# A change to a kernel

A Trainium2 kernel in Tile. Each change is traced through the code before it is run; then its result is given, and at the end why.

## The inputs

From the reference program:

~~~python
D_MODEL = 1024
BATCH = 1
SEQ = 1024
DEPTH = 1
MEM_LEN = 256
MIX_W = 512
N_BRANCH = 3
S5_GROUP_CH = 16
S5_GROUPS = MIX_W // S5_GROUP_CH
S5_STATE = 64
GLA_HEADS = 4
GLA_DK = 64
GLA_DV = 128
GLA_GATE_RANK = 16
GLA_TAU = 16.0
GLA_CHUNK = 64
ATT_GROUPS = ((128, 1), (512, 4), (2048, 16))
ATT_HEADS_PER_GROUP = 4
N_ATT_HEADS = ATT_HEADS_PER_GROUP * len(ATT_GROUPS)
ATT_HEAD_DIM = MIX_W // ATT_HEADS_PER_GROUP
ATT_BLOCK = 128
ALIBI_MAX_EXP = 8.0
X_HEADS = 4
X_HEAD_DIM = D_MODEL // X_HEADS
D_FF = 4 * D_MODEL
RMS_EPS = 1e-6
PROJ_WIDTHS = (MIX_W,
               GLA_HEADS * GLA_DK,
               GLA_HEADS * GLA_DK,
               GLA_HEADS * GLA_DV,
               GLA_GATE_RANK,
               GLA_HEADS * GLA_DV,
               N_ATT_HEADS * ATT_HEAD_DIM,
               N_ATT_HEADS * ATT_HEAD_DIM,
               N_ATT_HEADS * ATT_HEAD_DIM,
               N_BRANCH * D_MODEL)
D_IN = sum(PROJ_WIDTHS)
~~~

The reference program's inputs, by name, type and shape:

~~~text
x: float32 [1, 1024, 1024]
mem: float32 [1, 256, 1024]
g_mix: float32 [1, 1024]
w_in: float32 [1, 1024, 9744]
s5_a_re: float32 [1, 32, 64]
s5_a_im: float32 [1, 32, 64]
s5_log_step: float32 [1, 32]
s5_b_re: float32 [1, 32, 64, 16]
s5_b_im: float32 [1, 32, 64, 16]
s5_c_re: float32 [1, 32, 16, 64]
s5_c_im: float32 [1, 32, 16, 64]
s5_d: float32 [1, 512]
w_glu: float32 [1, 512, 512]
b_glu: float32 [1, 512]
w_gla_gate: float32 [1, 16, 256]
b_gla_gate: float32 [1, 256]
g_gla_out: float32 [1, 128]
w_branch: float32 [1, 3, 512, 1024]
w_out: float32 [1, 1024, 1024]
g_mem: float32 [1024]
g_cross: float32 [1, 1024]
w_xq: float32 [1, 1024, 1024]
w_xkv: float32 [1, 1024, 2048]
w_xo: float32 [1, 1024, 1024]
g_mlp: float32 [1, 1024]
w_up: float32 [1, 1024, 4096]
w_down: float32 [1, 4096, 1024]
g_final: float32 [1024]
~~~

## The kernel

This version passes the check below. Parts that the changes do not touch are left out, as marked.

~~~python
import math
from contextlib import ExitStack
import numpy as np
import concourse.bass as bass
import concourse.tile as tile
from concourse import mybir
F32 = mybir.dt.float32
F32R = mybir.dt.float32r
U8 = mybir.dt.uint8
AF = mybir.ActivationFunctionType
ALU = mybir.AluOpType
AX = mybir.AxisListType
PSUM = bass.MemoryType.PSUM
DRAM = bass.MemoryType.DRAM
P = 128
D = 1024
SEQ = 1024
NT = SEQ // P
KD = D // P
# ... lines 20 to 26 left out
NCH = SEQ // L5
# ... lines 28 to 30 left out
GV_AT = 1
DEF2 = 4
LOOK = 3
A_S, A_2, A_K, B_K, M_K, H0_S, E_K = 2, 1, 6, 1, 4, 4, 7
OUT = (NT, P, KD, P)
NWAIT = 2
S5_SAVED = {"GTr": [4, 128], "GTi": [4, 128], "CLr": [576], "CLi": [576], "Tz": [8, 128], "ctab": [516], "stab": [516]}
# ... lines 38 to 44 stand in the diff
GLA_LV = (0, 2, 4, 6)
GLA_OUT = (0, 2, 4, 5, 7, 9)
GLA_O1 = 4
GLA_PER = 16
GATES_EARLY = [(1, j) for j in range(4)] + [(0, j) for j in range(4)] + [(2, 0)]
class Sides:
    def __init__(self):
        self.live = []
    def add(self, gen, rate):
        s = [gen, rate, 0.0]
        self.live.append(s)
        return s
    def tick(self, w=1.0):
        for s in list(self.live):
            s[2] += s[1] * w
            while s[2] >= 1.0 and s in self.live:
                s[2] -= 1.0
                self._step(s)
    def _step(self, s):
        try:
            next(s[0])
        except StopIteration:
            self.live.remove(s)
    def finish(self, s):
        while s in self.live:
            self._step(s)
def body(tc, I, out):
    nc = tc.nc
    PE, V, S, G, SP = nc.tensor, nc.vector, nc.scalar, nc.gpsimd, nc.sync
    es = ExitStack()
    uid = [0]
    def T(pool, shape, tag, dt=F32, bufs=None):
        uid[0] += 1
        return pool.tile(shape, dt, tag=tag, name=f"{tag}_{uid[0]}", bufs=bufs)
    def pool(name, **kw):
        return tc.tile_pool(name=name, bufs=1, **kw)
    def open_pool(name, **kw):
        cm = pool(name, **kw)
        p = cm.__enter__()
        return p, lambda: cm.__exit__(None, None, None)
    cst = es.enter_context(pool("cst"))
    wp = es.enter_context(pool("wp"))
    slot = es.enter_context(pool("slot"))
    ev = es.enter_context(pool("ev"))
    pm = es.enter_context(tc.tile_pool(name="pm", bufs=3, space=PSUM))
    pq = es.enter_context(tc.tile_pool(name="pq", bufs=5, space=PSUM))
    dr = es.enter_context(tc.tile_pool(name="dr", bufs=1, space=DRAM))
    es.enter_context(tc.manual_schedule())
    def mtile(shape):
        return T(pm, shape, "m")
    def qtile(shape):
        return T(pq, shape, "q")
    def tt(eng, o, a, b, op):
        return eng.tensor_tensor(out=o, in0=a, in1=b, op=op)
    def mul(o, a, b, eng=None):
        return tt(eng or V, o, a, b, ALU.mult)
    def add(o, a, b, eng=None):
        return tt(eng or V, o, a, b, ALU.add)
    def sub(o, a, b, eng=None):
        return tt(eng or V, o, a, b, ALU.subtract)
    def ts(o, a, s1, op0, s2=None, op1=None, eng=None):
        kw = {} if op1 is None else dict(op1=op1)
        return (eng or V).tensor_scalar(out=o, in0=a, scalar1=s1, scalar2=s2, op0=op0, **kw)
    def stt(o, a, s, b, op0, op1):
        return V.scalar_tensor_tensor(out=o, in0=a, scalar=s, in1=b, op0=op0, op1=op1)
    def act(o, a, f, **kw):
        return S.activation(o, a, f, **kw)
    def f(ap):
        return ap.bitcast(F32)
    def split(hi, lo, src):
        S.copy(hi, src)
        sub(lo, src, f(hi))
    def mm(o, l, r, start=True, stop=True):
        PE.matmul(o, l, r, start=start, stop=stop)
    npool, close_n = open_pool("n0", side="right")
    xs = []
    def p0_x(t, q):
        x = T(npool, [P, KD, P], "x", bufs=4)
        q.dma_start(x, I["x"][t])
        xs.append(x)
    p0_x(0, SP)
    gv = T(cst, [P, 5, KD], "gv")
    G.dma_start(gv, I["c_g"])
    ident = T(cst, [P, P], "ident")
    S.dma_start(ident, I["c_ident"])
    lmask = T(cst, [P, 7 * 64], "lmask", U8)
    mhalf = T(cst, [P, 16], "mhalf")
    V.memset(mhalf, -0.5)
# ... lines 133 to 138 stand in the diff
    V.memset(hsum, 0.0)
    V.memset(hsum[0:64, 0:1], 1.0)
    V.memset(hsum[64:128, 1:2], 1.0)
    def tr(o, a):
        n = a.shape[0]
        PE.transpose(o, a, ident[:n, :n])
    A_hi = T(slot, [P, KD * SEQ], "A_hi", F32R)
    A_lo = T(slot, [P, KD * SEQ], "A_lo", F32R)
    H = [a.rearrange("p (k n) -> p k n", k=KD) for a in (A_hi, A_lo)]
    H2 = [a.rearrange("p (h k n) -> p h k n", h=2, k=KD) for a in (A_hi, A_lo)]
    sides = Sides()
# ... lines 150 to 157 stand in the diff
    def win(c0, n=256):
        plan(kp(w_in[:, c0:c0 + n]), 0)
    for j in range(2):
        win(C_LR + 264 * j, 264)
    for c in (C_U, C_U + 256, C_GQ, C_GK):
        win(c)
    for i, (n, j) in enumerate(GATES_EARLY):
# ... lines 165 to 168 left out
    plan(kp(I["w_glu"]))
    plan(kp(I["w_branch"][0, :, 0:512]))
    plan(kp(I["w_branch"][1, :, 0:512]))
    for n in (0, 1):
        plan(kp(I["w_branch"][n, :, 512:1024]))
    for ip in range(2):
        for g in range(3):
            c = (4 * g + 2 * ip) * P
            plan([kp(w_in[:, x + c:x + c + P]) for x in (C_AQ, C_AK)], 0)
            win(C_AV + c)
            plan([kp(w_in[:, x + c + P:x + c + 2 * P]) for x in (C_AQ, C_AK)], 0)
    for j in (1, 2, 3):
        win(C_GT + 2 * D + 256 * j)
    for j in range(2):
        plan(kp(I["w_branch"][2, :, 512 * j:512 * (j + 1)]))
    for nm, nb, g in (("w_out", 4, None), ("w_xkv", 8, 1), ("w_xq", 4, 2), ("w_xo", 4, None)):
# ... lines 185 to 195 stand in the diff
            self.i = 0
            self.n_load = 0
# ... lines 198 to 203 stand in the diff
                self.load()
            self.begin(0)
        def load(self):
            i, half = divmod(self.n_load, 2)
# ... lines 208 to 227 stand in the diff
            n = k * c
            for q in range(4):
                self.todo.append((hi[:, q * n // 4:(q + 1) * n // 4], lo[:, q * n // 4:(q + 1) * n // 4], q, n // 4, gains[i], k // 4))
        def tick(self):
            if self.todo:
                hi, lo, q, n, g, nk = self.todo.pop(0)
                raw = self.raw[0][:, q % 2 * n:q % 2 * n + n]
                if g is None:
                    split(hi, lo, raw)
                else:
                    for k in range(nk):
                        c = slice(k * n // nk, (k + 1) * n // nk)
                        gk = gv[:, g, nk * q + k:nk * q + k + 1]
                        act(hi[:, c], raw[:, c], AF.Copy, scale=gk)
                        stt(lo[:, c], raw[:, c], gk, f(hi[:, c]), ALU.mult, ALU.subtract)
# ... lines 243 to 253 stand in the diff
            return [x[:, :k * c].rearrange("p (k c) -> p k c", k=k) for x in (hi, lo)]
    ws = Stream()
    clock = [0.0, 0]
    TICK = 1280.0
    late = []
    def defer(fn, n=1):
        late.append((clock[1] + n, fn))
    def flush():
        while late:
            late.pop(0)[1]()
    def spend(ns):
        clock[0] += ns
        while clock[0] >= TICK:
            clock[0] -= TICK
            clock[1] += 1
            while late and late[0][0] <= clock[1]:
                late.pop(0)[1]()
            if clock[1] % 2 == 0:
                ws.tick()
            sides.tick()
    def gemm(ps, lhs, rhs, K, first=True, last=True):
        for k in range(K):
# ... lines 276 to 278 left out
            for d in rh.shape[1:]:
                n *= d
            ns = max(107.0, n / 2.4)
            mm(ps, lh, rh, start=(first and k == 0), stop=False)
            mm(ps, lh, rl, start=False, stop=False)
            mm(ps, ll, rh, start=False, stop=(last and k == K - 1))
# ... lines 285 to 294 left out
        ps = qtile([P, 16])[:, :len(cols)]
# ... lines 296 to 307 left out
        ps = qtile([P, dg.shape[1]])
# ... lines 309 to 312 left out
        act(sq, x, AF.Square, scale=SCN)
        V.tensor_reduce(out=dst, in_=sq.rearrange("p k n -> p n k"), op=ALU.add, axis=AX.X)
# ... lines 315 to 349 left out
    def r_evac(j, t, ps):
        c0, n = (16, 248) if j == 0 else (0, 264)
        d0 = 0 if j == 0 else 248
# ... lines 353 to 366 left out
    def s5a(p, prm):
        N = 16
        def t_(n=N):
            return T(p, [P, n], f"s5t{uid[0]}")
        are, aim, lst, dD, i32, Br, Bi, Cr, Ci = prm
# ... lines 372 to 381 left out
        act(rho, er, AF.Exp, scale=8.0)
# ... lines 383 to 417 left out
        def cmul(dst, a, b, n):
            d, s1, s2 = slice(*dst), slice(*a), b
# ... lines 420 to 422 left out
            t1, t2 = tmp1[:, :, :n], tmp2[:, :, :n]
# ... lines 424 to 434 left out
        t1 = T(p, [P, N, 16], "wt1")
# ... lines 436 to 452 left out
        for _ in range(3):
# ... lines 454 to 565 left out
        for i, nm in enumerate(("s5_b_re", "s5_b_im", "s5_c_re", "s5_c_im")):
# ... lines 567 to 574 left out
        ps = (mtile if i is None or i % 2 else qtile)([P, 264])
# ... lines 576 to 596 left out
    def roots(pieces, got, need):
        for pi, (a, b) in enumerate(pieces):
# ... lines 599 to 614 left out
    HALVES = [(0, 512), (512, 1024)]
# ... lines 616 to 650 left out
    for _ in lload:
# ... lines 652 to 657 left out
        for _ in range(4 // (NT - NI)):
            ws.tick()
        p1_gemm(t, 1, None)
    def fm(w, evac, rhs, nf=2, nh=2, K=KD, width=512, mid=None):
        for h in range(nh):
            for fi in range(nf):
                if h == 1 and fi == 0 and mid is not None:
                    mid()
                ps = mtile([P, width])
                gemm(ps, both(lambda x, k: w[x][:, k, fi * P:(fi + 1) * P]), both(lambda x, k: rhs(x, k, h)), K)
                evac(fi, h, ps)
    def fmH(w, evac):
        fm(w, evac, lambda x, k, h: H[x][:, k, h * 512:(h + 1) * 512])
    def tm(w, evac, lhs, n=256, K=KD, nt=NT, pre=None):
# ... lines 672 to 677 left out
    def s5b(p, GH):
        got = [{} for _ in range(5)]
        def load(qd, names):
            if qd > 3:
                return
            for n in names:
                if n == "Ug":
                    got[qd][n] = t = T(p, [P, 8, P], n, bufs=2)
                    u = U_d[qd].rearrange("(g c) (s k) -> s c g k", c=16, s=L5)
                    for s in range(L5):
                        SP.dma_start(t[s * 16:(s + 1) * 16], u[s])
                    continue
                t = got[qd][n] = T(p, [P] + S5_SAVED[n], n, bufs=2 if n in ("ctab", "stab") else 1)
                G.dma_start(t, s5_d[n][qd])
# ... lines 692 to 694 left out
        for _ in range(2):
            yield
        for qd in range(4):
# ... lines 698 to 711 left out
            c1, s1 = ctab[:, :, 1:], stab[:, :, 1:]
# ... lines 713 to 731 left out
            c_, s_ = ctab[:, :, 1:NCH], stab[:, :, 1:NCH]
# ... lines 733 to 759 left out
            for q in range(2):
# ... lines 761 to 763 left out
                hi, lo = (g_.rearrange("p (c t) -> p t c", t=L5)[:, 4 * q:4 * q + 4, :] for g_ in gh)
# ... lines 765 to 808 left out
    def gla(p, B, GQ, GK, GV):
# ... lines 810 to 813 left out
        def tpair(tp, base):
            sl = slice(tp * 256, (tp + 1) * 256)
# ... lines 816 to 827 left out
            def e1():
                mul(s["Qe"], s["Qe"], q_)
                act(s["Ke"], s["Ke"], AF.Exp, scale=1.0 / 16)
            def e2():
# ... lines 832 to 834 left out
            def e3():
# ... lines 836 to 889 left out
            def outp(t, o0):
# ... lines 891 to 904 left out
                def ob():
# ... lines 906 to 911 left out
                    st = r["st"] = T(ev, [P, 8], "gst", bufs=2)
# ... lines 913 to 926 left out
                def of():
                    hi = T(ev, [P, 4, P], "e1", F32R, bufs=2)
                    lo = T(ev, [P, 4, P], "e2", F32R, bufs=2)
# ... lines 930 to 939 left out
        ev_list.sort(key=lambda e: (e[0], e[1]))
        now = 0
        for tick, _, fn in ev_list:
# ... lines 943 to 946 left out
    def u_evac(j):
        ub = T(gin, [P, 2, L5, NCH], "GK" if j else "GQ")
        def fn(fi, h, ps):
            ps, rb = (x.rearrange("p (c s) -> p s c", s=L5) for x in (ps, RSB[:, h * 512:(h + 1) * 512]))
            mul(ub[:, fi, :, h * 64:(h + 1) * 64], ps, rb)
            if h:
                SP.dma_start(U_d[2 * j + fi], ub[:, fi].rearrange("p s c -> p (s c)"))
        return fn
    sd_r = sides.add(roots(HALVES[1:], {"in": 9}, 0), 1.0)
    for j in range(2):
        fm(ws.next(), u_evac(j), lambda x, k, h: H[x][:, k, h * 512:(h + 1) * 512],
           mid=(lambda: sides.finish(sd_r)) if j == 0 else None)
    GQ = T(gin, [P, 2, SEQ], "GQ")
    GK = T(gin, [P, 2, SEQ], "GK")
    GV = T(gin, [P, NT, 512], "GV")
    GB = T(gin, [P, 2, SEQ], "B")
    fmH(ws.next(), lambda fi, h, ps: stt(GQ[:, fi, h * 512:(h + 1) * 512], ps, 0.125, RSB[:, h * 512:(h + 1) * 512], ALU.mult, ALU.mult))
    fmH(ws.next(), lambda fi, h, ps: mul(GK[:, fi, h * 512:(h + 1) * 512], ps, RSB[:, h * 512:(h + 1) * 512]))
    def gate_evac(n, j):
        def fn(fi, h, ps):
            o = T(ev, [P, 512], {1: "e1", 2: "e1", 3: "e2"}.get(2 * h + fi, "e3") if (n, j) == (2, 3) else "e3", bufs=2)
            mul(o, ps, RSB[:, h * 512:(h + 1) * 512])
            SP.dma_start(GT_d[n, 2 * j + fi, :, h * 512:(h + 1) * 512], o)
        return fn
    for n, j in GATES_EARLY[:GV_AT]:
        fmH(ws.next(), gate_evac(n, j))
    sides.finish(sd_s5a)
    close_s5a()
    gtp, close_gt = open_pool("gtmp", side="right")
    sd_gla = [sides.add(gla_prep(gtp, GB), RATE["gprep"])] + [sides.add(gla(gtp, GB, GQ, GK, GV), RATE["gla"])]
    for j in range(2):
        tm(ws.next(), lambda t, ps: ts(GV[:, t, 256 * j:256 * (j + 1)], ps, RSC[:, t:t + 1], ALU.mult), lambda x, k, t: H[x][:, k, t * P:(t + 1) * P])
    def p2():
        while any(x in sides.live for x in sd_gla):
            yield
        close_gt()
# ... lines 983 to 989 stand in the diff
        G.dma_start(bgl, I["b_glu"])
        close_s5()
    sd_p2 = sides.add(p2(), 1.0)
# ... lines 993 to 999 stand in the diff
        sl = slice(h * 512, (h + 1) * 512)
        sg = T(ev, [P, 512], "e1", bufs=2)
        act(sg, ps, AF.Sigmoid, bias=bgl[:, fi:fi + 1])
        y = T(ev, [P, 512], "e2", bufs=2)
        add(y, f(GH[0][:, fi, sl]), f(GH[1][:, fi, sl]))
        mul(y, y, sg)
        defer(lambda: split(YA[0][:, fi, sl], YA[1][:, fi, sl], y))
    fm(ws.next(), glu_evac, lambda x, k, h: GH[x][:, k, h * 512:(h + 1) * 512], nf=4, K=4)
    def yb_load():
        for k in range(4):
            for x in range(2):
                G.dma_start(GH[x][:, k, :], YB_d[x][:, k, :])
                yield
    sd_yb = sides.add(yb_load(), RATE["yb"])
    def branches(jobs, lgbuf):
        flush()
        seq = [(job, fi, h) for job in jobs for h in range(2) for fi in range(4)]
        lgs, ms = {}, {}
        def fetch(i):
            if i < len(seq):
                (n, j), fi, h = seq[i][0][:2], *seq[i][1:]
                lgs[i] = lgbuf(i)
                SP.dma_start(lgs[i], GT_d[n, 4 * j + fi, :, h * 512:(h + 1) * 512])
        def fetch_m(i):
            if i < len(seq) and seq[i][0][3] is not None:
# ... lines 1025 to 1028 left out
        for i, ((n, j, Y, src, dst, before), fi, h) in enumerate(seq):
# ... lines 1030 to 1066 left out
    def att(ip, g, h, q, k, v, O, st):
# ... lines 1068 to 1075 left out
        def stA(h, b):
            first = (b % sub_b) == 0
# ... lines 1078 to 1119 left out
        if h == 1:
            ps = qtile([32, P])
            tr(ps, st.rearrange("p h w b -> p (h w b)"))
            s2 = T(apool, [32, P], "s2", bufs=2)
# ... lines 1124 to 1126 left out
    def merge(ip, O):
        Lt = []
        for _ in range(MW):
            yield
        for g in range(3):
            d = DIL[g]
            L = T(opool, [16, 2, P], f"L{g}")
            src = ST_d[ip][g].rearrange("(h w b) n -> h w (b n)", h=2, w=2)
# ... lines 1135 to 1143 left out
        for _ in range(MW):
            yield
        N = [16, P]
        mn = T(opool, N, "mg0")
        nm = [T(opool, N, f"mga{g}") for g in range(3)]
# ... lines 1149 to 1173 left out
        for _ in range(MW):
# ... lines 1175 to 1185 left out
        for _ in range(MW):
            yield
        for u, (h, c) in enumerate(units):
# ... lines 1189 to 1191 left out
            sl = slice(c * 256, (c + 1) * 256)
# ... lines 1193 to 1205 left out
    def v_columns(v, d):
# ... lines 1207 to 1219 left out
        def evac(fi, h, ps):
            e = T(ev, [P, 512], "e3", bufs=2)
            rb = RSB[:, h * 512:(h + 1) * 512]
            mul(e.rearrange("p (r m) -> p r m", r=d), *(x.rearrange("p (m r) -> p r m", r=d) for x in (ps, rb)))
            defer(lambda: turn(fi, h, e), 2)
# ... lines 1225 to 1230 left out
    for ip in range(2):
        Os_prev, Os = Os, []
        for g in range(3):
            d = DIL[g]
            st = T(apool, [P, 2, 2, 8], "st", bufs=2)
            def qk_block(h):
# ... lines 1237 to 1241 left out
                def fn(fi, h, ps):
                    rb = RSB[:, h * 512:(h + 1) * 512]
                    if d == 1:
                        o, i_ = qk[:, fi, h * 512:(h + 1) * 512], ps
                    else:
                        m = 512 // d
                        o = qk[:, fi, :].rearrange("p (r m) -> p r m", r=d)[:, :, h * m:(h + 1) * m]
                        i_, rb = (x.rearrange("p (m r) -> p r m", r=d) for x in (ps, rb))
# ... lines 1250 to 1267 left out
            O = T(o0pool if g == 0 else opool, [P, 2, SEQ], f"O{g}", bufs=2 if g == 0 else 1)
# ... lines 1269 to 1280 left out
    def p4():
        while prev in sides.live:
# ... lines 1283 to 1291 left out
        YC = state["YC"] = [T(yp, [P, 4, SEQ], f"YC{x}", F32R) for x in range(2)]
        for h in range(2):
            for k in range(4):
                sl = slice(h * 512, (h + 1) * 512)
                split(YC[0][:, k, sl], YC[1][:, k, sl], O0s[k // 2][:, k % 2, sl])
# ... lines 1297 to 1299 left out
    sd_mg = sides.add(p4(), RATE["tail"])
    for j in (1, 2, 3):
        fmH(ws.next(), gate_evac(2, j))
    while "YC" not in state:
        sides._step(sd_mg)
    YC, X, close_y, close_x = (state[x] for x in ("YC", "X", "close_y", "close_x"))
    def m_src(j):
        def src(fi, h):
            m = T(ev, [P, 512], f"e{2 - fi % 2}", bufs=2)
            SP.dma_start(m, M1_d[4 * j + fi, :, h * 512:(h + 1) * 512])
            return m
        return src
    def dst2(j):
        def dst(fi, h, ps, lg, m):
            mul(lg, ps, lg)
            add(m, lg, m, eng=G)
            defer(lambda: split(H2[0][:, h, 4 * j + fi, :], H2[1][:, h, 4 * j + fi, :], m), DEF2)
        return dst
    def lg2(i):
        return RSB[:, i % 2 * 512:(i % 2 + 1) * 512] if i % 4 > 1 else T(ev, [P, 512], "e3", bufs=2)
    branches([(2, j, YC, m_src(j), dst2(j), None) for j in range(2)], lg2)
    sides.finish(sd_mg)
    sides.finish(state["sd_x"])
    flush()
    close_y()
    kvpool, close_kv = open_pool("kv")
# ... lines 1326 to 1331 stand in the diff
    RCM = T(mpool, [P, 2], "RCM")
    def mem_norm():
        for t in range(2):
            x = T(mpool, [P, KD, P], "x")
            G.dma_start(x, I["mem"][t])
            yield
            tile_sq(mpool, x, SSM[:, t * P:(t + 1) * P])
# ... lines 1339 to 1345 left out
        S.copy(RSM, spread(dg))
    sd_mem = sides.add(mem_norm(), 0.2)
    def tn(ap):
        return ap.rearrange("p (t n) -> p t n", n=P)
    def residual(a, b, d, ps):
        c = X[:, a // P:b // P, d, :]
        add(c, c, tn(ps))
# ... lines 1353 to 1359 stand in the diff
        for j in range(nb):
            w = ws.next()
            for pi, (a, b) in enumerate(pieces):
                for fi in range(2):
                    if j == 0 and ready is not None:
                        ready(pi, fi)
                    ps = mtile([P, b - a])
                    gemm(ps, both(lambda x, k: w[x][:, k, fi * P:(fi + 1) * P]), both(lambda x, k: rhs(x, k, pi)), KD)
                    residual(a, b, 2 * j + fi, ps)
                last(j - nb + 1, pi)
    def xsplit(got, need):
        for h in range(2):
            for d in range(KD):
                while got["in"] < need(h, d):
                    yield
                c = X[:, 4 * h:4 * h + 4, d, :]
                hi, lo = (tn(x[:, h, d, :]) for x in H2)
                split(hi, lo, c)
                yield
            got["out"] = h + 1
    got1 = {"in": 0, "out": 0}
    sd_n1 = [sides.add(roots(HALVES, got1, 1), RATE["roots"]), sides.add(xsplit(got1, lambda h, d: h + 1), RATE["norm1"])]
    def last_w_out(j, pi):
        if j == 0:
            got1["in"] = pi + 1
    res_gemm(4, HALVES, lambda x, k, pi: H2[x][:, pi, k, :], last_w_out)
    sides.finish(sd_mem)
    for j in range(4):
        fm(ws.next(), lambda fi, h, ps: mul(KT[j // 2][:, 2 * (j % 2) + fi, :], ps, RSM), lambda x, k, h: MT[x][:, k, :], nh=1, width=MEM)
    for j in range(4):
        tm(ws.next(), lambda t, ps: cps(VM[t][:, 256 * j:256 * (j + 1)], ps, RCM[:, t:t + 1]),
           lambda x, k, t: MT[x][:, k, t * P:(t + 1) * P], nt=2)
    close_m()
# ... lines 1393 to 1398 stand in the diff
    cross = {"done": 0}
    def cross_attention():
        units = [(p, h) for p in range(4) for h in range(4)]
        KS = [a[:, :8 * MEM].rearrange("p (k m) -> p k m", k=8) for a in (A_hi, A_lo)]
        VS = [a[:, 8 * MEM:16 * MEM].rearrange("p (t d) -> p t d", t=2) for a in (A_hi, A_lo)]
        qs, sc, pr_, pt_, po_ = {}, {}, {}, {}, {}
        prs = None
        def ksplit(h):
            split(*(x[:, 2 * h:2 * h + 2, :] for x in KS), KT[h // 2][:, 2 * (h % 2):2 * (h % 2) + 2, :])
        def vsplit(n):
            t, c = n % 2, slice(n // 2 * 512, n // 2 * 512 + 512)
            split(*(x[:, t, c] for x in VS), VM[t][:, c])
        def qsplit(u):
# ... lines 1412 to 1415 left out
            hi, lo = t[:, 0], t[:, 1]
            q = QX[p // 2][:, 2 * h:2 * h + 2, p % 2 * 256:(p % 2 + 1) * 256]
            S.copy(hi, q)
            sub(lo, q, f(hi), eng=G)
            qs[u] = (hi, lo)
        def cA(u):
            p, h = units[u]
            qh, ql = qs.pop(u)
            ps = qtile([P, 2, MEM])
            for t in range(2):
                for i in range(2):
                    a = slice(t * P, (t + 1) * P)
                    kh, kl = (x[:, 2 * h + i, :] for x in KS)
                    mm(ps[:, t, :], qh[:, i, a], kh, start=(i == 0), stop=False)
# ... lines 1430 to 1432 left out
        def cS(u):
            ps = sc[u]
            st = T(ev, [P, 4, 2], "cst", bufs=4)
# ... lines 1436 to 1438 left out
        def cE(u):
            ps, st = sc.pop(u)
# ... lines 1441 to 1444 left out
        def cS2(u):
            pr, st = pr_[u]
# ... lines 1447 to 1449 left out
        def cB(u):
            pr, _ = pr_.pop(u)
# ... lines 1452 to 1512 left out
    def begin_cross():
        cross["side"] = sides.add(cross_attention(), RATE["cross"])
    for j in range(4):
        fm(ws.next(), lambda fi, h, ps: mul(QX[h][:, 2 * j + fi, :], ps, RSB[:, h * 512:(h + 1) * 512]),
           lambda x, k, h: H2[x][:, h, k, :], mid=begin_cross if j == 3 else None)
    def ready(pi, fi):
# ... lines 1519 to 1549 stand in the diff
    def fin(a, b, ss, quick):
        n = (b - a) // P
        for _ in range(0 if quick else 3):
            yield
        r4 = T(ev, [P, 4], "rs4", bufs=3)[:, :n]
        root_a(r4, [[x[:, t:t + P] for x in ss] for t in range(0, b - a, P)])
        for _ in range(2):
# ... lines 1557 to 1559 left out
        ps = spread(dg)
        yield
        if quick:
            S.copy(RSB[:, b - P:b], ps[:, b - a - P:])
        for t in range(n):
            for q in range(0, KD, 4):
                c = X[:, a // P + t, q:q + 4, :]
                pool_ = quick and t == n - 1 and q == 4
                rs = RSB[:, b - P:b] if pool_ else ps[:, t * P:(t + 1) * P]
                mul(c, c, rs.unsqueeze(1).to_broadcast([P, 4, P]), eng=G if pool_ else V)
                store(a // P + t, q, 4, (SP, S)[q // 4] if quick else SP)
                yield
    def down(js, pieces, final):
        ac, w = [acts.pop(j) for j in js], [ws.next()]
        for a, b in pieces:
            group = 4 if len(js) > 1 and a == 0 else 1
            for d0 in range(0, KD, group):
                pss = [qtile([P, b - a]) for _ in range(group)]
                for i in range(len(js)):
                    for x in range(group):
                        d = d0 + x
                        gemm(pss[x], both(lambda x, k: w[i][x][:, k, d * P:(d + 1) * P]),
                             both(lambda x, k: ac[i][x][:, k, a:b]), 2, i == 0, i == len(js) - 1)
                        if i < len(w) < len(js):
                            w.append(ws.next(ahead=False))
                for x in range(group):
                    final(a, b, d0 + x, pss[x])
    def to_x(a, b, d, ps):
        c = X[:, a // P:b // P, d, :]
        add(c, c, tn(ps))
    def to_out(a, b, d, ps):
        c = X[:, a // P:b // P, d, :]
        add(c, c, tn(ps))
        q = RSB[:, a:b] if d == 0 else T(ev, [P, 512], "e3", bufs=2)[:, :b - a]
        act(tn(q), c, AF.Square, scale=SCN)
        if 0 < d < KD - 1:
            add(RSB[:, a:b], RSB[:, a:b], q, eng=G)
        act(c, c, AF.Copy, scale=gv[:, 4, d:d + 1])
        if d == KD - 2 and b == SEQ:
            for x in list(sides.live):
                sides.finish(x)
        if d == KD - 1:
            g = fin(a, b, [RSB[:, a:b], q], b == SEQ)
            if b < SEQ:
                sides.add(g, RATE["fin"])
# ... lines 1605 to 1619 stand in the diff
    i = np.arange(P)
    lm = np.zeros((P, 7, 64), np.float32)
    for li, h in enumerate(LEVELS):
        nb = 64 // h
        iq = (np.arange(nb)[:, None] * 2 * h + h + np.arange(h)[None, :]).reshape(-1)
        lm[:, li, :] = ((i[:, None] // (2 * h) == iq[None, :] // (2 * h)) & (i[:, None] % (2 * h) < h))
    slopes = (2.0 ** (-8.0 * np.arange(1, 13, dtype=np.float32) / 12)).astype(np.float32)
# ... lines 1627 to 1642 left out
def _layout(inp):
    a = {k: np.asarray(v) for k, v in inp.items()}
    sq = {k: (v[0] if v.shape[0] == 1 else v) for k, v in a.items()}
# ... lines 1646 to 1653 left out
    sq["b_glu"] = sq["b_glu"].reshape(4, 128).T
    sq["b_gla_gate"] = sq["b_gla_gate"].reshape(2, 128).T
    for k in ("x", "mem"):
        sq[k] = sq[k].reshape(-1, P, KD, P).transpose(0, 3, 2, 1)
    sq["c_g"] = np.stack([sq[k].reshape(KD, P).T for k in ("g_mix", "g_mem", "g_cross", "g_mlp", "g_final")], 1)
    sq.update(_consts())
    return {k: np.ascontiguousarray(v) for k, v in sq.items()}
# ... lines 1661 to 1667 stand in the diff
        args[name] = nc.dram_tensor(f"in_{name}_dram", a.shape, mybir.dt.from_np(a.dtype), kind="ExternalInput").ap()
    out = nc.dram_tensor("out_0_dram", OUT, F32, kind="ExternalOutput").ap()
    with tile.TileContext(nc) as tc:
        body(tc, args, out)
    r = _run(nc, [arrays], core_ids=[0])
    return np.ascontiguousarray(r.results[0]["out_0_dram"].transpose(0, 3, 2, 1)).reshape(1, SEQ, D)
~~~

## The check

Each version is built for the chip and then run in the instruction-level simulator with its race detector on. The run must end, and the outputs must be finite and agree with the reference within bounds. A version can fail by a data race, a semaphore race, a deadlock, NaN or inf, wrong values, a read of memory that it has not written, or a refusal by the build. The simulator fills memory that was never written with NaN and refuses most reads of bytes that still belong to an earlier tile. Tile gives a tile its slot at its first write; tiles of one tag take their slots in the order in which the code first writes them, while other ready work may be reordered; a deadlock over slots is found when the kernel is built.

## Change 1, to the kernel above

~~~diff
--- before.py
+++ after.py
@@ -38,7 +38,7 @@
 MAGIC = 12582912.0
 PI2 = (6.28125, 0.0019350051879882812, 2 * math.pi - 6.28125 - 0.0019350051879882812)
 PI_IN = float(np.nextafter(np.float32(math.pi), np.float32(0)))
-RATE = {"s5prep": 0.5, "s5a": 1.05, "gprep": 0.7, "gla": 1.0, "s5b": 1.0, "att": 0.75, "merge": 0.75, "tail": 1.8, "loadx": 0.1, "cross": 1.9, "cross2": 2.0, "norm1": 0.8, "norm2": 1.8, "roots": 1.0, "fin": 1.6, "yb": 0.8}
+RATE = {"s5prep": 0.5, "s5a": 1.05, "gprep": 0.7, "gla": 1.0, "s5b": 1.0, "att": 0.75, "merge": 0.75, "tail": 1.8, "loadx": 0.1, "cross": 1.9, "cross2": 2.0, "norm1": 0.8, "norm2": 1.8, "roots": 1.0, "fin": 1.6, "yb": 0.8, "combine": 0.6, "combine2": 1.6, "refill": 1.0}
 GLA_PRE = (0, 2, 4, 6, 8)
 GLA_L0 = 4
 GLA_SP = 2
@@ -133,6 +133,8 @@
     act(T(cst, [P, 16], "warm"), mhalf, AF.Sigmoid)
     RSB = T(cst, [P, SEQ], "RSB")
     RSC = T(cst, [P, 8], "RSC")
+    bgl = T(cst, [P, 8], "bgl")[:, 0:4]
+    T(ev, [P, 56], "pad")
     ones = T(cst, [P, P], "ones")
     V.memset(ones, 1.0)
     hsum = T(cst, [P, 2], "hsum")
@@ -150,8 +152,13 @@
     state = {}
     blocks, gains = [], []
     def plan(src, g=None):
-        blocks.append(src if isinstance(src, list) else [src])
+        src = src if isinstance(src, list) else [src]
+        k = src[0].shape[1] // 2
+        blocks.append([[x[:, i * k:(i + 1) * k, :] for x in src] for i in range(2)])
         gains.append(g)
+    def plan7(a, b):
+        blocks.append([[a], [b]])
+        gains.append("seven")
     def kp(ap):
         return ap.rearrange("(k p) c -> p k c", p=P)
     w_in = I["w_in"]
@@ -185,11 +192,16 @@
         for j in range(nb):
             plan(kp(I[nm][:, 256 * j:256 * (j + 1)]), g)
     NB = FF // 256
-    for j in range(NB + 1):
-        if j < NB:
-            plan(kp(I["w_up"][:, 256 * j:256 * (j + 1)]), 3)
-        if j:
-            plan(kp(I["w_down"][256 * (j - 1):256 * j, :]))
+    NC7 = 3
+    for j in range(NB):
+        w = kp(I["w_up"][:, 256 * j:256 * (j + 1)])
+        plan7(w[:, 0:4, :], w[:, 4:8, :])
+    for c in range(NC7):
+        for m in range(4):
+            w = I["w_down"][1024 * c:1024 * (c + 1), 256 * m:256 * (m + 1)].rearrange("(k x p) c -> x p k c", x=2, p=P)
+            plan7(w[0], w[1])
+    for j in range(4 * NC7, NB):
+        plan(kp(I["w_down"][256 * j:256 * (j + 1), :]))
     HB = 1056
     class Stream:
         def __init__(self):
@@ -198,6 +210,8 @@
             self.raw = []
             self.hl = {}
             self.todo = []
+            self.sums, self.n_hi, self.n_lo, self.done, self.started = {}, 0, 0, 0, False
+            self.queue7, self.parts, self.pair = [], {}, None
             for x in range(3):
                 if x == 2:
                     p0_x(1, SP)
@@ -208,20 +222,23 @@
             self.n_load += 1
             if i >= len(blocks):
                 return
-            src = blocks[i]
+            src = blocks[i][half]
             k, c = src[0].shape[1], sum(x.shape[2] for x in src)
             r = T(wp, [P, HB], "raw", bufs=3)
-            v = r[:, :k // 2 * c].rearrange("p (k c) -> p k c", k=k // 2)
+            v = r[:, :k * c].rearrange("p (k c) -> p k c", k=k)
             a = 0
             for x in src:
-                SP.dma_start(v[:, :, a:a + x.shape[2]], x[:, half * (k // 2):(half + 1) * (k // 2), :])
+                SP.dma_start(v[:, :, a:a + x.shape[2]], x)
                 a += x.shape[2]
             self.raw.append(r)
         def begin(self, i):
             if i >= len(blocks):
                 return
-            src = blocks[i]
-            k, c = src[0].shape[1], sum(x.shape[2] for x in src)
+            if gains[i] == "seven":
+                self.queue7 += [(i, n) for n in range(7)]
+                return
+            src = blocks[i][0]
+            k, c = 2 * src[0].shape[1], sum(x.shape[2] for x in src)
             hi = T(wp, [P, 2 * HB], "whi", F32R, bufs=2)
             lo = T(wp, [P, 2 * HB], "wlo", F32R, bufs=2)
             self.hl[i] = (hi, lo, k, c)
@@ -243,11 +260,75 @@
                 if q % 2:
                     self.raw.pop(0)
                     self.load()
+                return
+            if self.n_lo < len(self.queue7):
+                self.tick7()
+            elif self.queue7 and self.done >= self.n_lo - 4 and self.i < len(blocks) and gains[self.i] != "seven" and self.i not in self.hl:
+                self.begin(self.i)
+        def quarter(self, half, m):
+            return self.raw[half][:, :4 * 256].rearrange("p (k c) -> p k c", k=4)[:, :, m * P:(m + 1) * P]
+        def tick7(self):
+            if self.n_lo < self.n_hi:
+                n = self.n_lo
+                self.n_lo += 1
+                hi, lo, src = self.parts[n]
+                sub(lo, src, f(hi))
+                if n % 7 == 5:
+                    self.raw.pop(0)
+                    self.load()
+            n = self.n_hi
+            free = n // 4 == 0 or (n // 4 == 1 and self.started) or self.done >= 4 * (n // 4 - 1)
+            if n < len(self.queue7) and free and (n % 7 in (0, 4, 5) or n in self.sums):
+                if n % 4 == 0:
+                    self.pair = [T(wp, [P, 2 * HB], nm, F32R, bufs=2) for nm in ("whi", "wlo")]
+                hi, lo = (x[:, n % 4 * 512:(n % 4 + 1) * 512].rearrange("p (k c) -> p k c", k=4) for x in self.pair)
+                src = {0: lambda: self.quarter(0, 0), 4: lambda: self.quarter(0, 0), 5: lambda: self.quarter(0, 1)}.get(n % 7, lambda: self.sums.pop(n))()
+                if n % 7 == 2:
+                    self.s2 = src
+                S.copy(hi, src)
+                self.parts[n] = (hi, lo, src)
+                self.n_hi += 1
+            n = self.n_hi
+            while n < len(self.queue7) and n % 7 in (0, 4, 5):
+                n += 1
+            if n >= len(self.queue7) or n in self.sums or n - self.n_hi > 1 or (n % 7 == 1 and self.n_lo < n - 1):
+                return
+            if n % 7 == 6:
+                out = self.s2
+            else:
+                out = T(ev, [P, 512], "e3", bufs=2).rearrange("p (k c) -> p k c", k=4)
+            if n % 7 == 1:
+                add(out, self.quarter(0, 1), self.quarter(1, 1), eng=G)
+                self.s1 = out
+            elif n % 7 == 2:
+                sub(out, self.s1, self.quarter(0, 0), eng=G)
+            elif n % 7 == 3:
+                sub(out, self.quarter(0, 0), self.quarter(0, 1), eng=G)
+                self.raw.pop(0)
+                self.load()
+            else:
+                sub(out, self.quarter(0, 0), out, eng=G)
+            self.sums[n] = out
+        def product(self):
+            self.started = True
+            if self.done % 7 == 0:
+                self.i += 1
+                if self.i < len(blocks) and gains[self.i] == "seven":
+                    self.begin(self.i)
+            while self.n_lo <= self.done:
+                before = (self.n_lo, self.n_hi, len(self.sums))
+                self.tick7()
+                assert before != (self.n_lo, self.n_hi, len(self.sums)), before
+            return self.parts.pop(self.done)[:2]
         def next(self, ahead=True):
             i = self.i
             self.i += 1
             while self.todo:
                 self.tick()
+            if i not in self.hl:
+                self.begin(i)
+                while self.todo:
+                    self.tick()
             if ahead:
                 self.begin(i + 1)
             hi, lo, k, c = self.hl.pop(i)
@@ -983,7 +1064,6 @@
         close_gin()
         ghp, state["close_gh"] = open_pool("gh")
         GH = state["GH"] = [T(ghp, [P, 4, SEQ], f"GH{x}", F32R) for x in range(2)]
-        bgl = state["bgl"] = T(ghp, [P, 4], "bgl")
         s5p, close_s5 = open_pool("s5b")
         sd_p2[1] = RATE["s5b"]
         yield from s5b(s5p, GH)
@@ -993,7 +1073,7 @@
     for n, j in GATES_EARLY[GV_AT:]:
         fmH(ws.next(), gate_evac(n, j))
     sides.finish(sd_p2)
-    GH, bgl = (state[x] for x in ("GH", "bgl"))
+    GH = state["GH"]
     ypool, close_y = open_pool("yy")
     YA = [T(ypool, [P, 4, SEQ], f"YA{x}", F32R) for x in range(2)]
     def glu_evac(fi, h, ps):
@@ -1326,6 +1406,7 @@
     KT = [T(kvpool, [P, 4, MEM], f"kv{x}") for x in range(2)]
     VM = [T(kvpool, [P, D], f"kv{2 + x}") for x in range(2)]
     mpool, close_m = open_pool("mem")
+    T(mpool, [P, 8], "pad")
     MT = [T(mpool, [P, KD, MEM], f"MT{x}", F32R) for x in range(2)]
     SSM = T(mpool, [P, MEM], "SSM")
     RSM = T(mpool, [P, MEM], "RSM")
@@ -1353,7 +1434,7 @@
         if d == 0:
             act(tn(RSB[:, a:b]), c, AF.Square, scale=SCN)
             return
-        q = T(ev, [P, 512], "e3", bufs=2)[:, :b - a]
+        q = T(ev, [P, 512], "e2", bufs=2)[:, :b - a]
         act(tn(q), c, AF.Square, scale=SCN)
         add(RSB[:, a:b], RSB[:, a:b], q, eng=G)
     def res_gemm(nb, pieces, rhs, last, ready=None):
@@ -1393,6 +1474,7 @@
     for x in sd_n1:
         sides.finish(x)
     cpool, close_c = open_pool("crs")
+    T(cpool, [P, 8], "pad")
     QX = [T(cpool, [P, 8, 512], f"qx{x}") for x in range(2)]
     OX = []
     SC = 1.0 / 16
@@ -1519,31 +1601,220 @@
         cross["side"][1] = RATE["cross2"]
         while cross["done"] < (2, 3, 4)[pi]:
             sides._step(cross["side"])
-    got2 = {"in": 0, "out": 0}
+    ORD = (1, 5, 6, 7, 2, 4, 3)
+    mis, close_mis = open_pool("mis", side="right")
+    ng = T(cst, [P, 4], "ng")
+    ts(ng, gv[:, 3, 0:4], -1.0, ALU.mult)
+    BQ = {i: [a[:, n * 2048:(n + 1) * 2048] for a in (A_hi, A_lo)] for n, i in enumerate(ORD[:4])}
+    def bq(i, k):
+        return [x[:, k * 512:(k + 1) * 512] for x in BQ[i]]
+    def msb(tag="fm"):
+        return T(mis, [P, 512], "fm", bufs=6) if tag == "fm" else T(ev, [P, 512], tag, bufs=2)
+    got2 = {"in": 0, "j": 0, "free": False, "end": False}
     sd_n2 = []
+    filled = {}
+    def combine():
+        def gk(k):
+            return gv[:, 3, k:k + 1]
+        def x(h, d):
+            return X[:, 4 * h:4 * h + 4, d, :]
+        def gsplit(i, k, src, g):
+            hi, lo = (tn(y) for y in bq(i, k))
+            act(hi, src, AF.Copy, scale=g)
+            stt(lo, src, g, f(hi), ALU.mult, ALU.subtract)
+        while got2["j"] < 2:
+            yield
+        t1 = []
+        for k in range(4):
+            gsplit(1, k, x(0, k), gk(k))
+            y = msb("e1")
+            act(tn(y), x(1, k), AF.Copy, scale=gk(k))
+            t1.append(msb())
+            stt(tn(t1[k]), x(0, k), ng[:, k:k + 1], tn(y), ALU.mult, ALU.add)
+            yield
+            split(*bq(5, k), t1[k])
+            yield
+        for ks, ready in (((0, 1), "free"), ((2, 3), "end")):
+            while not got2[ready]:
+                yield
+            for k in ks:
+                z = msb("e2")
+                stt(tn(z), x(1, k + 4), gk(k + 4), tn(t1[k]), ALU.mult, ALU.subtract)
+                split(*bq(6, k), z)
+                stt(tn(t1[k]), x(0, k + 4), gk(k + 4), tn(z), ALU.mult, ALU.subtract)
+                yield
+            for k in ks:
+                y = msb("e1")
+                act(tn(y), x(1, k), AF.Copy, scale=gk(k))
+                stt(tn(y), x(1, k + 4), gk(k + 4), tn(y), ALU.mult, ALU.subtract)
+                split(*bq(7, k), y)
+                yield
+        filled[6] = filled[7] = True
+        for k in range(4):
+            gsplit(2, k, x(0, k + 4), gk(k + 4))
+            yield
+        filled[2] = True
+        for k in range(4):
+            hi, lo = bq(4, k)
+            S.copy(hi, t1[k])
+            sub(lo, t1[k], f(hi), eng=G)
+            yield
+        filled[4] = True
+        for k in range(4):
+            y = msb()
+            hi, lo = bq(3, k)
+            act(tn(y), x(1, k + 4), AF.Copy, scale=gk(k + 4))
+            S.copy(hi, y)
+            sub(lo, y, f(hi), eng=G)
+            yield
+        filled[3] = True
+    sd_c = sides.add(combine(), RATE["combine"])
     def last_xo(j, pi):
         if j == -1 and pi == 2:
-            sd_n2.append(sides.add(xsplit(got2, lambda h, d: (0 if d < 6 else 1, 1 if d < 6 else 3)[h]), RATE["norm2"]))
             sd_n2.append(sides.add(roots(THIRDS, got2, 1), RATE["roots"]))
+        if pi == 2:
+            got2["j"] = j + 4
         if j == 0:
             got2["in"] = pi + 1
+            got2["free"] = True
     res_gemm(4, THIRDS, lambda x, k, pi: OX[pi - 1][:, x, k, :] if pi else H2[x][:, 1, k, :], last_xo, ready)
     close_c()
+    close_kv()
     fpool, close_f = open_pool("ffn")
-    while got2["out"] < 1:
-        sides._step(sd_n2[0])
+    for n, i in enumerate(ORD[4:]):
+        BQ[i] = [T(fpool, [P, 2048], f"b{n}{x}", F32R) for x in range(2)]
+    got2["end"] = True
+    sd_c[1] = RATE["combine2"]
+    ACT_d = T(dr, [NC7, 7, 4, P, 512], "ACT_d")
+    ACR_d = T(dr, [NB - 4 * NC7, 2, 2, P, 512], "ACR_d")
+    fills, loads = [], []
+    def refill():
+        while len(loads) < 5 and len(loads) < len(fills):
+            r = msb()
+            SP.dma_start(r, fills[len(loads)][2])
+            loads.append(r)
+        if not fills or fills[0][0] > ws.done:
+            return False
+        _, key, _, (hi, lo) = fills.pop(0)
+        r = loads.pop(0)
+        S.copy(hi, r)
+        sub(lo, r, f(hi), eng=G if filled.get("n", 0) % 3 == 2 else V)
+        filled["n"] = filled.get("n", 0) + 1
+        if not fills or fills[0][1] != key:
+            filled[key] = True
+        return True
+    def refilling():
+        while True:
+            refill()
+            yield
+    def need(key):
+        while not filled.get(key):
+            if key in (2, 3, 4, 6, 7) and sd_c in sides.live:
+                sides._step(sd_c)
+            else:
+                assert refill(), key
+    def seven(key, on):
+        def prod(i, ps, first, mid=None):
+            need(key(i))
+            hi, lo = ws.product()
+            for k in range(4):
+                bh, bl = bq(i, k)
+                mm(ps, hi[:, k, :], bh, start=(first and k == 0), stop=False)
+                mm(ps, hi[:, k, :], bl, start=False, stop=False)
+                mm(ps, lo[:, k, :], bh, start=False, stop=(k == 3))
+                if k == 1 and mid is not None:
+                    mid()
+                if k < 3:
+                    spend(3 * 512 / 2.4)
+            clock[0] += 3 * 512 / 2.4
+            ws.done += 1
+        a = mtile([P, 512])
+        prod(1, a, True)
+        d = qtile([P, 512])
+        prod(5, d, True)
+        b = mtile([P, 512])
+        prod(6, b, True)
+        u, v = msb("e1"), msb("e1")
+        S.copy(u, b)
+        def with_u():
+            add(u, u, a)
+            on[0](u)
+        c = qtile([P, 512])
+        prod(7, c, True, with_u)
+        add(v, u, c)
+        on[1](v, d)
+        prod(2, a, False)
+        on[2](a)
+        prod(4, c, False)
+        on[3](u, c)
+        prod(3, d, False)
+        on[4](u, v, d)
+    filled[1] = filled[5] = True
+    R0, R1 = RSB[:, 0:512], RSB[:, 512:1024]
+    def up(j):
+        c, n = divmod(j, 4)
+        whole = c == NC7
+        st = {}
+        def put(i, src):
+            if whole:
+                return
+            SP.dma_start(ACT_d[c, i - 1, n], src)
+        def put2(fi, h, src):
+            if whole:
+                SP.dma_start(ACR_d[n, fi, h], src)
+        def relu2(o, src, rb):
+            stt(o, src, 0.0, rb, ALU.max, ALU.mult)
+            act(o, o, AF.Square)
+        def on_v(v, d):
+            if j == 0:
+                for x in sd_n2:
+                    sides.finish(x)
+            add(v, v, d)
+            relu2(v, v, R1)
+            put(3, v)
+            put2(1, 1, v)
+        def on_11(a):
+            st["r"] = r = msb("e2")
+            relu2(r, a, R0)
+            put(1, r)
+            put2(0, 0, r)
+        def on_21(u, c_):
+            st["w"] = w = msb("e2")
+            add(w, c_, u)
+            relu2(w, w, R0)
+            put(2, w)
+            put2(1, 0, w)
+        def on_12(u, v, d):
+            add(u, u, d)
+            relu2(u, u, R1)
+            put2(0, 1, u)
+            if whole:
+                return
+            def sums():
+                r, w = st["r"], st["w"]
+                t1, t2, t4 = msb(), msb(), msb()
+                sub(t1, u, r, eng=G)
+                sub(t2, v, t1, eng=G)
+                sub(u, v, u, eng=G)
+                sub(t4, w, t2, eng=G)
+                for i, t in ((5, t1), (6, t2), (7, u), (4, t4)):
+                    put(i, t)
+            defer(sums)
+        seven(lambda i: i, (lambda u: None, on_v, on_11, on_21, on_12))
+    def down7(c, m):
+        d0, d1 = 2 * m, 2 * m + 1
+        def x(h, d):
+            return X[:, 4 * h:4 * h + 4, d, :]
+        def to(h, d, t, eng=None):
+            add(x(h, d), x(h, d), tn(t), eng=eng)
+        def on_u(u):
+            to(1, d0, u, G)
+            to(0, d1, u, G)
+        def on_v(v, d):
+            to(1, d1, d)
+            to(1, d1, v, G)
+        seven(lambda i: (c, i), (on_u, on_v, lambda a: to(0, d0, a), lambda u, c_: to(0, d1, c_), lambda u, v, d: to(1, d0, d)))
     acts = {}
-    def up(j):
-        a = [T(fpool, [P, 2, SEQ], f"ac{x}", F32R, bufs=2) for x in range(2)]
-        def evac(fi, h, ps):
-            r = T(ev, [P, 512], "e2", bufs=2)
-            stt(r, ps, 0.0, RSB[:, h * 512:(h + 1) * 512], ALU.max, ALU.mult)
-            act(r, r, AF.Square)
-            sl = slice(h * 512, (h + 1) * 512)
-            defer(lambda: split(a[0][:, fi, sl], a[1][:, fi, sl], r))
-        fm(ws.next(), evac, lambda x, k, h: H2[x][:, h, k, :],
-           mid=(lambda: [sides.finish(x) for x in sd_n2]) if j == 0 else None)
-        acts[j] = a
     def store(t, q, n, eng):
         k = slice(q, q + n)
         eng.dma_start(out[t][:, k, :], X[:, t, k, :])
@@ -1605,15 +1876,41 @@
                 return
             for _ in g:
                 pass
-    up(0)
-    for j in range(NB - 1):
-        up(j + 1)
-        flush()
-        if j < NB - 2:
-            down([j], HALVES, to_x)
+    def refills(block, tail):
+        n0 = 7 * block
+        c = (block - NB + 1) // 4
+        if not tail:
+            for p_, i in enumerate(ORD):
+                for k in range(4):
+                    fills.append((n0 + p_ + 1, (c, i), ACT_d[c, i - 1, k], bq(i, k)))
+            return
+        for n in range(NB - 4 * NC7):
+            acts[4 * NC7 + n] = a = [x.rearrange("p (f n) -> p f n", f=2) for x in BQ[ORD[n]]]
+            for fi in range(2):
+                for h in range(2):
+                    fills.append((n0 + n + 1, ("tail", n), ACR_d[n, fi, h], [x[:, fi, h * 512:(h + 1) * 512] for x in a]))
+    sd_f = None
+    for j in range(NB):
+        if j == NB - 1:
+            flush()
+            refills(j, False)
+            sd_f = sides.add(refilling(), RATE["refill"])
+        up(j)
+    flush()
+    for c in range(NC7):
+        for m in range(4):
+            if m == 3:
+                refills(NB + 4 * c + 3, c == NC7 - 1)
+            down7(c, m)
+    for j in range(4 * NC7, NB - 2):
+        need(("tail", j - 4 * NC7))
+        down([j], HALVES, to_x)
+    for j in range(NB - 2, NB):
+        need(("tail", j - 4 * NC7))
+    sides.live.remove(sd_f)
     down([NB - 2, NB - 1], THIRDS, to_out)
     close_f()
-    close_kv()
+    close_mis()
     close_x()
     es.close()
 def _consts():
@@ -1661,7 +1958,7 @@
 def kernel(**inputs):
     import concourse.bacc as _bacc
     from concourse.bass_utils import run_bass_kernel_spmd as _run
-    nc = _bacc.Bacc("TRN2", target_bir_lowering=False, num_devices=1)
+    nc = _bacc.Bacc("TRN2", target_bir_lowering=False, num_devices=1, dynamic_dma_scratch_size=4096)
     arrays, args = {}, {}
     for name, a in _layout(inputs).items():
         arrays[f"in_{name}_dram"] = a
~~~

### Trace

1. The hunks in order.
- `RATE` gains three keys. `bgl` moves to `cst`, and an unwritten `pad` is added to `ev`.
- `plan` stores halves; `plan7` stores two [P,4,256] pieces. The up and down blocks become 16 + 12 "seven" blocks plus four ordinary ones.
- `Stream` gains `tick7` and `product`, using tags `raw`, `whi`, `wlo` and `e3`.
- `residual` takes `e2`. Pads are added to `mem` and `crs`.
- A new right-side pool `mis` holds `fm` (6 slots). `combine` fills `BQ` in A_hi/A_lo and in `ffn`.
- `seven`, `down7` and `refill` are new and `up` is rewritten, with DRAM tiles `ACT_d` and `ACR_d`. `close_kv` moves earlier. The DMA scratch becomes 4096.

2. Is the seven-product algebra right? Weight items in order are A11, S1=A21+A22, S2=S1-A11, S3=A11-A21, A12, A22, S4=A12-S2, matched to products 1,5,6,7,2,4,3. On the activation side, t1 = -B11+B12, z = B22-t1, then t1 = B21-z, which is minus the usual T4; product 7 uses B22-B12. Outputs: `a` = P1+P2; `u` = P1+P6; `c` = P7+P4 is added to `u`, which is right for the negated T4; `v+d` = U3+P5; finally `u+d` = U2+P5+P3. All four agree with Winograd's form.

3. Do the PSUM accumulations survive the pause? `prod(2, a, False)` starts without clearing, into a bank that P1 wrote wholly. The Trainium skill's PSUM page says set bits accumulate and allows a synchronised mid-group read. `with_u` reads `a` before P2, `on_v` reads `d` before P3, and `add(v, u, c)` precedes P4. `a` and `b` take two of three `pm` slots, `c` and `d` two of five `pq`. Each is a full 2 KiB bank, so no other tile's start flag clears them.

4. `tick7` by hand on `e3`, with two slots.
- Trip 1: hi(0), sum 1 into slot A.
- Trip 2: lo(0), hi(1), sum 2 into slot B.
- Trip 3: lo(1), hi(2), sum 3 needs slot A. The readers of s1 are sum 2, hi(1) and lo(1), all already emitted.
- Trip 4: lo(2), hi(3); next sum is 6, distance 2, return.
- Trip 5: lo(3), hi(4), sum 6 in place in s2, whose lo(2) is out.
- Trips 6 and 7: lo(4), hi(5), then lo(5) with a raw pop, then hi(6).
- Trip 8: lo(6), hi(7), sum 8. Both earlier tiles have all readers emitted.

No slot wait points forward.

5. Does any quarter read the wrong raw half? Sum 3 pops the first half after lo(0). hi(4) needs hi(3), hence sum 3, so `quarter(0, 0)` is then A12. Sum 6 falls in the same call as hi(4), before the pop at lo(5). For item 8 the guard `n % 7 == 1 and self.n_lo < n - 1` holds until lo(6), after the pop.

6. whi/wlo slots. Pair 0 replaces the block before the last w_xo block; pair 1 waits for `self.started`, which is after that block's matmuls. Pair p needs `done >= 4*(p-1)`, so pair p-2 has been used up. There are 28*7 = 196 items, exactly 49 pairs. At done = 189 `self.i` becomes the first ordinary down block, and `self.done >= self.n_lo - 4` allows `begin` from 192, when pair 47 is finished. `next()` then takes that same index. In `product` the blocked item always satisfies `free` at n = done, so the progress assert holds.

7. Can `combine` overwrite live data? BQ[1] and BQ[5] are columns 0 to 4095 of A_hi/A_lo, where KS and VS lie. Writing starts at `got2["j"] >= 2`; by then `ready` has stepped cross attention to `done` = 4. BQ[6] and BQ[7] are the `H2[x][:, 1]` half, last read by piece 0 of the last w_xo block, and `free` is set just after it. Stage (0,1) reads d = 4,5 (block 2 finished); stage (2,3) reads d = 6,7 after `end`.

8. `filled[1] = filled[5] = True` is unconditional; is the first stage really emitted? Blocks 2 and 3 spend about 20480 ns each, 16 ticks each; 32 ticks at 0.6 give about 19 steps, against about 8 needed. The stage finishes in code order before product 1, and Tile then orders the data.

9. `e1`, `e2` and `fm`. `combine` takes `e1` for y in the stages before `filled[6]`, which `need(6)` completes before `u` and `v` are first written. `u`, `v`, `r` and `w` stay until `sums`, deferred one tick; the next `up` spends 1920 ns inside product 1 and more in product 5, so `sums` is emitted before the next `S.copy(u, b)`. `fm` peaks at four t1 plus one y, later three in `sums`, later five loads, against six slots. Blocks 12 to 15 skip `sums`, so loads in `up(15)` meet none.

10. Refills. `refills(15)` has thresholds 106 to 112, one above each product's index, so a BQ region is rewritten only after its last use; at down block 0, done = 112 and every `need` can advance. Blocks 19 and 23 repeat this, and block 27 fills the four tail regions. ACT_d sources come from `up(0..11)`, flushed before; ACR_d is read after the second `flush()`. `"(k x p) c -> x p k c"` makes x the even or odd 128-row block, which matches fi in `up`. `sides.live.remove(sd_f)` precedes the loop in `to_out` that finishes every side, so the endless generator is not drained.

11. Legality. GpSimd operands such as `u`, `v`, raw, t1, X and BQ are all SBUF; every PSUM operand goes to VectorE or ScalarE, one per VectorE instruction. `bgl` is loaded by `G.dma_start(bgl, I["b_glu"])` before `glu_evac`. `ng` is written before `combine` starts.

12. Space and scratch. `ffn` holds six 8 KiB tiles against four before, while the 16 KiB `kv` pool is now closed first; that cancels. `mis` adds 12 KiB, equal to the scratch reduction if the default is the 16 KiB carveout. The total cannot be formed from the printed lines. The Trainium skill's hang page warns of too many descriptors for the carveout on the Pool queue; the shapes of several GpSimd DMAs are omitted, so this is not settled. Whether cross attention holds `e2` across yields while `residual` uses it is also in omitted lines.

13. Weighing: no printed line yields a fault. The riskiest new access is product 1 reading BQ[1] under an unconditional flag; `got2["j"]` with the 19 steps closes it. The residual risks are the SBUF total, the smaller scratch and omitted users of `e2`. The forecast is a pass.

Verdict before the run: it passes the check (chance of passing: 75 in 100).

### Result

The version deadlocked.

~~~text
DeadlockException: Deadlock detected!
Tile raw_2127_14196 (needed by I-14197, InstDMACopy from kernel.py::231) is waiting for a slot of tag 'raw' of pool 'wp' (bufs=3); all of that tag's slots are held by raw_2085_13831, raw_2090_13876, raw_2112_14069.
Tile whi_2116_14111 (needed by I-14113, InstTensorCopy from kernel.py::288) is waiting for a slot of tag 'whi' of pool 'wp' (bufs=2); all of that tag's slots are held by whi_2080_13800, whi_2105_14027.
If the tiles on a line above must be live at the same time, raise bufs= for their tag or give some of them another tag.
  line 1967, in kernel: with tile.TileContext(nc) as tc:
~~~

## Trying a fix

Both lines name one stall in `tick7`. `whi_2116` is written by the copy into `hi` and waits for two slots, likely the last `w_xo` block (`whi_2080`) and pair 0 (`whi_2105`). In `free`, the clause meant to hold pair 1 back, `n // 4 == 1 and self.started`, is bypassed: for `n` = 4 the last clause reads `self.done >= 0`, always true. Step 6 took that clause for a wait. So `next()` queues the first seven block, and ticks emit pair 1 while matmuls that read the `w_xo` block are still to be emitted; copies queued behind it cannot run. `raw_2127` follows: the load after lo(5) needs the half that hi(4) and hi(5) read. The repair must require `self.started` for every pair after pair 0. More `whi` slots would only cost space.

~~~diff
--- before.py
+++ after.py
@@ -278,5 +278,5 @@
                     self.load()
             n = self.n_hi
-            free = n // 4 == 0 or (n // 4 == 1 and self.started) or self.done >= 4 * (n // 4 - 1)
+            free = n // 4 == 0 or (self.started and self.done >= 4 * (n // 4 - 1))
             if n < len(self.queue7) and free and (n % 7 in (0, 4, 5) or n in self.sums):
                 if n % 4 == 0:
~~~

Item 4 now waits for the first `product`, after every matmul of the last `w_xo` block; later pairs keep their count. While stalled, `n_hi` is 4 and the next sum, 6, is at distance 2, so no raw half is popped early. `product` sets `started` before its loop, so its assert can progress. No space is added. During the stall the `e3` tile of `s2` stays live; a left-out `e3` user could block on it. Later phases, never reached before, may hide another fault. Chance of passing: 69 in 100.

The patched version stopped with an error in the simulator.

~~~text
RuntimeError: I-14391: start=False matmul into m_2140_14264 outside an open accumulation group in that PSUM bank (none started, already stopped, or the data belongs to another group): missing start=True?
~~~

### A second try, on top of the first

The first fault is gone: the build schedules and the run reaches `seven`. A second fault that it hid now shows. `m_2140_14264` is an `mtile`, likely `a`. `prod(1, a, True)` ends its group with `stop=(k == 3)`; `prod(2, a, False)` then issues `start=False` into the closed group, which the simulator refuses. `prod(4, c, False)` and `prod(3, d, False)` repeat it, the latter after `prod(5, d, True)`. Step 3 weighed set bits and mid-group reads, but overlooked the stop flag. Each bank is read between its two products; two options to weigh are that the groups stay open over those reads, or that each product gets its own group. The second needs no read of an open group: `on_v` takes products 1, 7 and 5 into `r`, `w`, `u`, `v` or X, and products 2, 4 and 3 start fresh banks.

~~~diff
--- before.py
+++ after.py
@@ -1743,10 +1743,13 @@
         prod(7, c, True, with_u)
         add(v, u, c)
-        on[1](v, d)
-        prod(2, a, False)
+        on[1](u, v, a, c, d)
+        a = mtile([P, 512])
+        prod(2, a, True)
         on[2](a)
-        prod(4, c, False)
+        c = qtile([P, 512])
+        prod(4, c, True)
         on[3](u, c)
-        prod(3, d, False)
+        d = qtile([P, 512])
+        prod(3, d, True)
         on[4](u, v, d)
     filled[1] = filled[5] = True
@@ -1766,20 +1769,26 @@
             stt(o, src, 0.0, rb, ALU.max, ALU.mult)
             act(o, o, AF.Square)
-        def on_v(v, d):
+        def on_v(u, v, a, c_, d):
             if j == 0:
                 for x in sd_n2:
                     sides.finish(x)
+            st["r"] = r = msb("e2")
+            S.copy(r, a)
+            st["w"] = w = msb("e2")
+            add(w, u, c_)
             add(v, v, d)
+            add(u, u, d)
             relu2(v, v, R1)
             put(3, v)
             put2(1, 1, v)
         def on_11(a):
-            st["r"] = r = msb("e2")
-            relu2(r, a, R0)
+            r = st["r"]
+            add(r, r, a)
+            relu2(r, r, R0)
             put(1, r)
             put2(0, 0, r)
         def on_21(u, c_):
-            st["w"] = w = msb("e2")
-            add(w, c_, u)
+            w = st["w"]
+            add(w, w, c_)
             relu2(w, w, R0)
             put(2, w)
@@ -1811,5 +1820,8 @@
             to(1, d0, u, G)
             to(0, d1, u, G)
-        def on_v(v, d):
+        def on_v(u, v, a, c_, d):
+            to(0, d0, a)
+            to(0, d1, c_)
+            to(1, d0, d)
             to(1, d1, d)
             to(1, d1, v, G)
~~~

Every product now starts and stops its own group, and all reads follow a stop. The sums stay: `r` is P1+P2, `w` is U+P7+P4, `u` gains P5 then P3; X gets the same terms. `pm` needs three banks at most, `pq` four of five with older ones released in turn. `r` and `w` keep the two `e2` slots, taken after the roots finish and after the previous `sums`. No SBUF is added. Untested refill, tail and numerical bounds remain the risk. Chance of passing: 77 in 100.

The patched version passed the check.

The run confirms that the build schedules, that no product is refused, and that the outputs agree; the patched version was not run on a chip. The two patches cure both faults for the check. The second gives up summing products 1+2, 7+4 and 5+3 in PSUM: it pays with extra ScalarE and VectorE instructions in `up` and extra VectorE adds in `down7`. Its hunks were tested only together. The first try's "More `whi` slots would only cost space" is too strong: a third slot for `whi` and `wlo` would have held pair 1 beside the `w_xo` block and pair 0, since pair 2 still waits for `done >= 4`; that was not run, and whether the space is there cannot be read from the printed lines.

## Why change 1 failed

A third tile of a two-slot tag is first written only when an earlier one's last use is done; the message and `bufs=2` give this rule. Before the change, in the printed uses of `next()`, `begin(i + 1)` took its slot only once every matmul of block i-1 was in the code.

The second fault has its own rule, which the simulator's message gives: a `start=False` matmul, issued as `mm` issues it here with only `start` and `stop` set, must join a group that is open in its bank. A `stop=True` ends the group for the simulator, whatever the written-bits say. The Trainium skill's PSUM page describes the bits differently: the last-matmul flag has no observable effect, and a matmul without the first flag adds where the bit is set. By that page the old sums would have added up on the hardware; the simulator still refuses them. Before the change, no group in the printed lines was reopened: `gemm` stopped only at its last K, and `down` kept a bank open over its two blocks.

On a chip. The build stops while the instructions are being ordered, so no program exists and nothing reaches a chip.

The trace in hindsight. Step 6 went wrong: "pair 1 waits for `self.started`, which is after that block's matmuls." It read the middle clause and never evaluated the third with p = 1, although the next sentence wrote `done >= 4*(p-1)`. Its inference that pair p-2 has been used up holds from p = 2; for p = 1 the previous holder is the w_xo block, which `done` does not count.

Step 4 placed hi(4) in trip 5. Step 8's 16 ticks per block give about 8 stream ticks, so trip 5 lands inside the last w_xo block. "No slot wait points forward" covered `e3` only and was not extended to `whi`, `wlo` and `raw`.

Step 3 settled how the hardware accumulates, but did not ask whether the simulator accepts a `start=False` matmul into a group already stopped. The run after the first patch refused exactly that. Step 13's "no printed line yields a fault" is false twice: the `free` line yields one, and `stop=(k == 3)` with `prod(2, a, False)` yields the other.

To carry over. When a prefetcher gates a two-slot tag with an or of conditions, evaluate every clause at the first indices, and check that the earlier holder's last reader is already emitted, especially where the holder belongs to another scheme that the counter does not count. When a PSUM bank is added to after a pause, check the start and stop flags of the whole sequence as well as the written-bits.
